# A change to a kernel

A Trainium2 kernel in raw Bass. Each change is traced through the code before it is run; then its result is given, and at the end why.

## The inputs

From the reference program:

~~~python
D_MODEL = 1024
BATCH = 1
SEQ = 512
DEPTH = 2
CHUNK = 64
N_A_LAYERS = DEPTH // 2
N_B_LAYERS = DEPTH - N_A_LAYERS
EPS = 1e-6
GLA_HEADS = 4
GLA_DK = D_MODEL // 2
GLA_DV = D_MODEL
GLA_HK = GLA_DK // GLA_HEADS
GLA_HV = GLA_DV // GLA_HEADS
GLA_GATE_RANK = 16
GLA_TAU = 16.0
GLA_IN = 2 * GLA_DK + 2 * GLA_DV + GLA_GATE_RANK
MLA_HEADS = 16
MLA_NOPE = 64
MLA_ROPE = 32
MLA_QK = MLA_NOPE + MLA_ROPE
MLA_V = 64
MLA_Q_RANK = 384
MLA_KV_RANK = 256
ROPE_THETA = 10000.0
Q_BLOCK = 128
FFN_HIDDEN = -(-8 * D_MODEL // (3 * 256)) * 256
kernel_name = 'yoco_gla_mla_hybrid'
_drawn_inputs = setup_inputs
def setup_inputs(seed: int = 0) -> dict:
    key = jax.random.key(seed)
    ks = jax.random.split(key, 24)
    f32 = jnp.float32
    na, nb = N_A_LAYERS, N_B_LAYERS
    out_scale = (2.0 * DEPTH) ** -0.5
    def w(k, shape, fan_in, scale=1.0):
        return jax.random.normal(k, shape, f32) * (scale * fan_in ** -0.5)
    def gain(k, shape):
        return 1.0 + 0.02 * jax.random.normal(k, shape, f32)
    x = jax.random.normal(ks[0], (BATCH, SEQ, D_MODEL), f32)
    start = jax.random.randint(ks[1], (BATCH, 1), 0, 4096, dtype=jnp.int32)
    positions = start + jnp.arange(SEQ, dtype=jnp.int32)[None, :]
    return {
        'x': x,
        'positions': positions,
        'a_norm': gain(ks[2], (na, D_MODEL)),
        'a_w_in': w(ks[3], (na, D_MODEL, GLA_IN), D_MODEL),
        'a_w_gate_up': w(ks[4], (na, GLA_GATE_RANK, GLA_DK), GLA_GATE_RANK),
        'a_b_gate': 0.1 * jax.random.normal(ks[5], (na, GLA_DK), f32),
        'a_out_norm': gain(ks[6], (na, GLA_HV)),
        'a_w_out': w(ks[7], (na, GLA_DV, D_MODEL), GLA_DV, out_scale),
        'b_norm': gain(ks[8], (nb, D_MODEL)),
        'b_w_dq': w(ks[9], (nb, D_MODEL, MLA_Q_RANK), D_MODEL),
        'b_q_latent_norm': gain(ks[10], (nb, MLA_Q_RANK)),
        'b_w_uq': w(ks[11], (nb, MLA_Q_RANK, MLA_HEADS * MLA_QK), MLA_Q_RANK),
        'b_q_norm': gain(ks[12], (nb, MLA_QK)),
        'b_w_out': w(ks[13], (nb, MLA_HEADS * MLA_V, D_MODEL), MLA_HEADS * MLA_V, out_scale),
        'kv_norm': gain(ks[14], (D_MODEL,)),
        'kv_w_down': w(ks[15], (D_MODEL, MLA_KV_RANK + MLA_ROPE), D_MODEL),
        'kv_latent_norm': gain(ks[16], (MLA_KV_RANK,)),
        'kv_w_up': w(ks[17], (MLA_KV_RANK, MLA_HEADS * (MLA_NOPE + MLA_V)), MLA_KV_RANK),
        'k_norm': gain(ks[18], (MLA_QK,)),
        'f_norm': gain(ks[19], (DEPTH, D_MODEL)),
        'f_w_in': w(ks[20], (DEPTH, D_MODEL, 2 * FFN_HIDDEN), D_MODEL),
        'f_w_out': w(ks[21], (DEPTH, FFN_HIDDEN, D_MODEL), FFN_HIDDEN, out_scale),
    }
def setup_inputs(seed=0):
    import zlib
    import numpy as np
    out = dict(_drawn_inputs(seed))
    spreads = {}
    factors = {'a_norm': 4.362,
     'a_b_gate': 4.104,
     'a_out_norm': 8.0,
     'b_norm': 8.0,
     'b_q_latent_norm': 8.0,
     'b_q_norm': 8.0,
     'kv_norm': 8.0,
     'kv_latent_norm': 8.0,
     'k_norm': 8.0,
     'f_norm': 5.181}
    for name, (base, spread) in spreads.items():
        noise = np.random.default_rng([zlib.crc32(name.encode()), seed]).standard_normal(out[name].shape)
        drawn = base * np.exp(spread * noise) if base else spread * noise
        out[name] = __import__('jax').numpy.asarray(drawn.astype(out[name].dtype))
    for name, factor in factors.items():
        out[name] = (out[name] * factor).astype(out[name].dtype)
    return out
~~~

## The kernel

This version passes the check below. Parts that the changes do not touch are left out, as marked.

~~~python
from contextlib import ExitStack
import numpy as np
import concourse.bass as bass
from concourse import mybir
ALU = mybir.AluOpType
ACT = mybir.ActivationFunctionType
F32 = mybir.dt.float32
F32R = mybir.dt.float32r
I32 = mybir.dt.int32
AX_X = mybir.AxisListType.X
P = 128
D = 1024
S = 512
CHUNK = 64
EPS = 1e-6
KT = D // P
NT = S // P
NCH = S // CHUNK
GH, HK, HV, GRANK, TAU = 4, 128, 256, 16, 16.0
DK, DV = GH * HK, GH * HV
MH, NOPE, ROPE, QK, MV = 16, 64, 32, 96, 64
HALF = ROPE // 2
QRANK, KVRANK = 384, 256
QT, CT = QRANK // P, KVRANK // P
THETA = 10000.0
GROUPS = 4
HG = MH // GROUPS
UNITS = HG * NT
AHEAD = 3
FF = -(-8 * D // (3 * 256)) * 256
FT = FF // P
DOWN = ((0, 6), (6, 6), (12, 5), (17, 5))
RING = 4
SLAB = 1024
NEG = -1.0e30
MAGIC = 1.5 * 2.0 ** 23
L_GL = 0
L_Q = L_GL + 1
L_K = L_Q + GH
L_V = L_K + GH
L_R = L_V + 8
L_WO = L_R + KT
L_UP1 = L_WO + KT
L_DN1 = L_UP1 + 2 * FT
L_CQ = L_DN1 + 4 * KT
L_C = L_CQ + QT
L_Q0 = L_C + 1
L_C1 = L_Q0 + 2
L_KR = L_C1 + 1
L_GRP = L_KR + 1 - 2
L_WOB = L_GRP + 4 * GROUPS
L_UP2 = L_WOB + KT
L_DN2 = L_UP2 + 2 * FT
L_END = L_DN2 + 4 * KT
T_X = 0
T_GL = T_X + KT
T_Q = T_GL + 1
T_K = T_Q + GH
T_V = T_K + GH
T_R = T_V + 8
T_WO = T_R + KT
T_UP1 = T_WO + KT
T_DN1 = T_UP1 + 2 * FT
T_CQ = T_DN1 + KT
T_C = T_CQ + QT
T_KR = T_C + CT
T_KRT = T_KR + 1
T_WOB = T_KRT + 1
T_UP2 = T_WOB + KT
T_DN2 = T_UP2 + 2 * FT
V_A, V_BG, V_AO, V_B, V_QL, V_KV, V_CL, V_F, V_QN, V_KN = 0, 8, 12, 14, 22, 25, 33, 35, 51, 52
NVEC = 53
TURN = [int(h, 16) / 2.0 ** (12 * (j + 1)) / 4.0 for j, h in enumerate(("A2F", "983", "6E4", "E44", "152"))]
PIECES = ([("q", t) for t in range(NT)] + [("kv", t) for t in range(NT)]
          + [("qt", 0), ("qt", 1), ("qt", 2), ("kt", 0), ("kt", 1), ("kt", 2), ("kt", 3), ("qt", 3)])
COUNTED = [0]
for _kind, _t in PIECES:
    COUNTED.append(COUNTED[-1] + (not (_kind in ("kv", "q") and _t == NT - 1)))
NCOUNTED = COUNTED[-1]
GROUP_SLABS = ((0, 2, HG * QK), (2, 1, HG * QK), (0, 1, HG * P), (1, 1, HG * P))
def group_slab(c):
    return GROUP_SLABS[c][1] * GROUP_SLABS[c][2]
class Links:
    def __init__(self, engine, sem):
        self.engine, self.sem, self.n, self.off = engine, sem, 0, 0
    def __call__(self, instruction):
        instruction.then_inc(self.sem, 1)
        self.n += 1
        self.engine.wait_ge(self.sem, self.off + self.n)
    def enter(self, i, per, first=0):
        self.start, self.per, self.first, self.off = self.n, per, first, (i - first) * per
    def leave(self, times):
        assert self.n - self.start == self.per, (self.n - self.start, self.per)
        self.n, self.off = self.start + self.per * times, 0
def trunk(nc, x, positions, a_norm, a_w_in, a_w_gate_up, a_b_gate, a_out_norm, a_w_out,
# ... lines 96 to 98 left out
    with ctx:
        def sb(name, shape, dt=F32, stack=ctx):
            return stack.enter_context(nc.sbuf_tensor(name, shape, dt))
        def sem(name):
            return ctx.enter_context(nc.semaphore(name))
# ... lines 104 to 107 left out
        ident = sb("ident", [P, P])
# ... lines 109 to 147 left out
        (kv_n, q_n, k_n, sq_g, rope_c, v_cur, c_h, c_l, cq_h, cq_l, kr, o_n, k_tt, q_tt, prob, prob_t) = overlay(
            "mla",
            [("kv_n", [P, NT, HG * P]), ("q_n", [P, UNITS, QK]), ("k_n", [P, UNITS, QK]), ("sq_g", [P, UNITS, QK]),
             ("rope_c", [P, 8, NT, HALF])],
            [("v_cur", [P, NT, HG, MV]), ("c_h", [P, CT, S], F32R), ("c_l", [P, CT, S], F32R),
             ("cq_h", [P, QT, S], F32R), ("cq_l", [P, QT, S], F32R), ("kr", [P, 4, NT, ROPE]), ("o_n", [P, NT, P])],
# ... lines 154 to 159 left out
        bank = [ctx.enter_context(nc.psum_tensor(f"bank{n}", [P, S], F32)) for n in range(8)]
        STAT, KV_BANKS, O_BANKS = 4, (4, 5), (6, 7)
        PT_BANK, PV_BANKS, PIECE = 4, (5, 6), 7
        FIRST_PIECES = (5, 6, 7)
        Y_BANKS = (5, 6)
        x_in, vec_in, gate_in = sem("x_in"), sem("vec_in"), sem("gate_in")
        w_in = [sem(f"w_in{n}") for n in range(RING)]
        w_hi, w_lo = sem("w_hi"), sem("w_lo")
        slab_done = sem("slab_done")
# ... lines 169 to 191 left out
        mask_rows = sem("mask_rows")
# ... lines 193 to 199 left out
        def at_least(eng, s, value):
            if not isinstance(value, int) or value > 0:
                eng.wait_ge(s, value)
        block = ctx.enter_context(nc.Block())
        @block.sync
        def _(sp):
# ... lines 206 to 208 left out
            def load(n, off, src, cols):
                k = src.shape[1]
                if not (isinstance(off, int) and n + off < RING):
                    sp.wait_ge(w_lo, n + off - RING + 1)
                sp.dma_start(w_raw[:, n % RING, 0:k * cols].rearrange("p (k c) -> p k c", c=cols), src)\
                    .then_inc(w_in[n % RING], 16)
            def by_rows(w):
                return w.rearrange("(k p) n -> p k n", p=P)
            def columns(n, w, m0, count):
                for m in range(count):
                    load(n + m, 0, by_rows(w)[:, :, (m0 + m) * P:(m0 + m + 1) * P], P)
# ... lines 220 to 229 left out
            def ffn(n_up, n_dn, layer):
                up, dn = by_rows(f_w_in[layer]), by_rows(f_w_out[layer])
                with sp.Fori(0, FT // 2) as i:
                    for c in range(4):
                        src = up[:, :, (c % 2) * FF:(c % 2 + 1) * FF]
                        load(n_up + c, 4 * i, src[:, :, bass.ts(2 * i + c // 2, P)], P)
                with sp.Fori(0, KT) as i:
                    for c, (k, kn) in enumerate(DOWN):
                        load(n_dn + c, 4 * i, dn[:, k:k + kn, bass.ts(i, P)], P)
            ffn(L_UP1, L_DN1, 0)
            columns(L_CQ, b_w_dq[0], 0, QT)
            def group_load(n, off, g, c):
                k, kn, cols = GROUP_SLABS[c]
                load(n, off, by_rows(b_w_uq[0] if c < 2 else kv_w_up)[:, k:k + kn, bass.ts(g, cols)], cols)
            columns(L_C, kv_w_down, 0, 1)
            for c in range(2):
                group_load(L_Q0 + c, 0, 0, c)
            columns(L_C1, kv_w_down, 1, 1)
            load(L_KR, 0, by_rows(kv_w_down)[:, :, KVRANK + ROPE - P:KVRANK + ROPE], P)
            for c in range(2, 4):
# ... lines 250 to 256 left out
        def _(pool):
            pool.memset(ident[:, :], 0.0).then_inc(pool_step, 1)
            pool.memset(mask[:, :], 1.0).then_inc(pool_step, 1)
            pool.memset(w_gate[:, :], 0.0).then_inc(w_gate_zero, 1)
            pool.memset(ones[:, :], 1.0)
            pool.memset(att[:, :, :], 0.0)
            for j in range(HALF):
                pool.memset(inv_freq[:, j:j + 1], float(np.float32(THETA ** (-j / HALF))))
            pool.memset(t2[:, 1, :], 1.0).then_inc(pool_step, 1)
            pool.wait_ge(pool_step, 3)
            pool.affine_select(out=ident[:, :], in_=ident[:, :], compare_op=ALU.not_equal, fill=1.0, base=0,
                               pattern=[[-1, P]], channel_multiplier=1).then_inc(pool_step, 1)
            pool.affine_select(out=mask[:, :], in_=mask[:, :], compare_op=ALU.is_ge, fill=0.0, base=0,
                               pattern=[[1, P]], channel_multiplier=-1).then_inc(pool_step, 1)
            pool.memset(t2[:, 1, :].rearrange("p (c n) -> p c n", n=CHUNK)[:, :, 0:1], 0.0).then_inc(pool_step, 1)
            pool.wait_ge(pool_step, 6)
            pool.memset(mask[0:CHUNK, CHUNK:P], 0.0).then_inc(const_done, 1)
            def lo(n, off, size):
                pool.wait_ge(w_hi, n + off + 1)
                s = n % RING
                pool.tensor_tensor(w_l[:, s, 0:size], w_raw[:, s, 0:size], w_h[:, s, 0:size].bitcast(F32),
                                   ALU.subtract).then_inc(w_lo, 1)
            def run(n, size, first, count):
                with pool.Fori(0, count // 4) as i:
                    for c in range(4):
                        lo(n + c, 4 * i, size)
            def down(n):
                with pool.Fori(0, KT) as i:
                    for c, (_, kn) in enumerate(DOWN):
                        lo(n + c, 4 * i, kn * P)
            lo(L_GL, 0, SLAB)
            run(L_Q, SLAB, 0, L_DN1 - L_Q)
            down(L_DN1)
            for n in range(L_CQ, L_GRP + 4):
                lo(n, 0, group_slab(n - L_Q0) if L_Q0 <= n < L_C1 else group_slab(n - L_GRP) if n > L_KR else SLAB)
            link = Links(pool, pool_link)
            by_head = [w[:, :, :].rearrange("p (t h) n -> p t h n", h=HG) for w in (q_n, k_n)]
            def factors(scale, h):
                return scale[:, :].rearrange("p (t h) -> p t h", h=HG)[:, :, h:h + 1]
            def query_rows(gi):
                pool.wait_ge(qsq, gi + 1)
                x1, x2 = (by_head[0][:, :, :, NOPE + j * HALF:NOPE + (j + 1) * HALF] for j in range(2))
                space = [t2[:, j // 2, (j % 2) * (S // 2):(j % 2 + 1) * (S // 2)].rearrange("p (t h n) -> p t h n", h=HG, n=HALF)
                         for j in range(4)]
                for j, x_half in enumerate((x1, x2, x1, x2)):
                    last = pool.tensor_tensor(space[j], x_half,
                                              rope_c[:, j, :, :].rearrange("p t (a n) -> p t a n", a=1).to_broadcast([P, NT, HG, HALF]),
                                              ALU.mult)
                link(last)
                pool.tensor_tensor(x1, space[0], space[1], ALU.subtract)
                link(pool.tensor_tensor(x2, space[2], space[3], ALU.add))
                pool.wait_ge(q_fac, gi + 1)
                for h in range(HG):
                    rows_ = by_head[0][:, :, h, :]
                    pool.tensor_tensor(rows_, rows_, factors(q_scale, h).to_broadcast([P, NT, QK]), ALU.mult).then_inc(q_rows, 1)
            def key_rows(gi):
                pool.wait_ge(k_fac, gi + 1)
                for h in range(HG):
                    rows_ = by_head[1][:, :, h, :]
                    pool.tensor_tensor(rows_[:, :, 0:NOPE], kv_n[:, :, h * P:h * P + NOPE],
                                       factors(k_scale, h).to_broadcast([P, NT, NOPE]), ALU.mult)
                    pool.tensor_tensor(rows_[:, :, NOPE:QK], kr[:, 1, :, :], factors(k_scale, h).to_broadcast([P, NT, ROPE]),
                                       ALU.mult).then_inc(k_rows, 1)
            with pool.Fori(0, GROUPS - 1) as g:
                link.enter(g, 2)
                query_rows(g)
# ... lines 323 to 337 left out
        def _(pe):
            def mm(o, lhs, rhs, start, stop):
                return pe.matmul(o, lhs, rhs, start=start, stop=stop)
            def mm3(o, lhs_h, lhs_l, rhs_h, rhs_l, start, stop):
                mm(o, lhs_h, rhs_l, start, False)
                mm(o, lhs_l, rhs_h, False, False)
                return mm(o, lhs_h, rhs_h, False, stop)
            def slab(n, cols):
                s = n % RING
                return [w[:, s, 0:SLAB // cols * cols].rearrange("p (k c) -> p k c", c=cols) for w in (w_h, w_l)]
            def wait_slab(n, off=0):
                pe.wait_ge(w_lo, n + off + 1)
            def wait_tile(tile, off=0):
                at_least(pe, tile_taken, tile + off - 3)
            def column_tile(n, tile, act_h, act_l, off=0, tile_off=None, parts=None, midway=None):
                tile_off = off if tile_off is None else tile_off
                wait_slab(n, off)
                wait_tile(tile, tile_off)
                wh, wl = slab(n, P)
                for k in range(KT):
# ... lines 358 to 361 left out
                    last = mm3(bank[tile % 4][:, :], wh[:, k, :], wl[:, k, :], act_h[:, k, :], act_l[:, k, :],
                               k == 0, k == KT - 1)
                last.then_inc(slab_done, 1)
            def stat_sum(s, spreads, ready, count, squares=acc, col=0):
                pe.wait_ge(ready, count)
                at_least(pe, stat_read, s)
                at_least(pe, spread_sb, spreads)
                for t in range(NT):
                    last = mm(bank[STAT][:, t:t + 1], squares[:, t * P:(t + 1) * P], ones[:, 0:1], True, True)
                last.then_inc(stat_ps, 1)
            def stat_spread(b):
                pe.wait_ge(diag_done, b + 1)
                for t in range(NT):
                    last = mm(bank[STAT][:, t * P:(t + 1) * P], ones[:, :], diag[:, t, :], True, True)
                last.then_inc(spread_ps, 1)
# ... lines 377 to 379 left out
            pe.transpose(bank[STAT][:, 0:NVEC], rows[0:NVEC, :], ident[0:NVEC, 0:NVEC])
            pe.transpose(bank[STAT][:, NVEC:NVEC + NT], pos_f[0:NT, :], ident[0:NT, 0:NT]).then_inc(vec_ps, 1)
            pe.wait_ge(x_in, 16 * NT)
            for m in range(KT):
# ... lines 384 to 403 left out
            for c in range(2):
                for j in range(4):
                    wait_slab(L_V + 4 * c + j)
                    wh, wl = slab(L_V + 4 * c + j, S)
                    for t in range(NT):
                        if j == 0:
                            wait_tile(T_V + 4 * c + t)
                        for k in range(2):
                            kk = 2 * j + k
                            last = mm3(bank[(T_V + t) % 4][:, :], a_h[:, kk, t * P:(t + 1) * P], a_l[:, kk, t * P:(t + 1) * P],
                                       wh[:, k, :], wl[:, k, :], kk == 0, kk == KT - 1)
                    last.then_inc(slab_done, 1)
            def gla_head(h):
                pe.wait_ge(g_prep, h + 1)
# ... lines 418 to 460 left out
            def project_out(n, tile, ready, count):
                with pe.Fori(0, KT // 4) as i:
                    for c in range(4):
                        column_tile(n + c, tile + c, a_h, a_l, 4 * i, parts=(ready, count - KT) if c == 0 else None)
            project_out(L_WO, T_WO, o_lo, KT)
            def ffn_up(n, tile, s, spreads, xs):
                column_tile(n, tile, b_h, b_l, parts=(x_lo, xs - KT))
                stat_sum(s, spreads, x_acc, xs)
                column_tile(n + 1, tile + 1, b_h, b_l)
                stat_spread(spreads)
                for c in (2, 3):
                    column_tile(n + c, tile + c, b_h, b_l)
                with pe.Fori(1, FT // 2) as i:
                    for c in range(4):
                        column_tile(n + c, tile + c, b_h, b_l, 4 * i)
            def ffn_down(n, tile, hidden, last_layer):
                def down_tile(m, i):
                    for c, (k0, kn) in enumerate(DOWN):
                        wait_slab(n + 4 * m + c, 16 * i)
                        wh, wl = slab(n + c, P)
                        if c == 0:
                            wait_tile(tile + m, 4 * i)
                        for k in range(kn):
                            if m == 0:
                                pe.wait_ge(f_lo, hidden - FT + k0 + k + 1)
                            last = mm3(bank[(tile + m) % 4][:, :], wh[:, k, :], wl[:, k, :], hid_h[:, k0 + k, :], hid_l[:, k0 + k, :],
                                       k0 + k == 0, k0 + k == FT - 1)
                        last.then_inc(slab_done, 1)
                def turn_back(m, i, first):
                    pe.wait_ge(tile_taken, tile + m + 4 * i + 1)
                    if not first:
                        pe.wait_ge(y_sb, m + 4 * i - 1)
                    for t in range(NT):
                        last = pe.transpose(bank[Y_BANKS[m % 2]][:, t * P:(t + 1) * P], t2[:, m % 2, t * P:(t + 1) * P], ident[:, :])
                    last.then_inc(y_ps, 1)
# ... lines 496 to 513 left out
            def piece(u, gi, dst, waiting, slabs=L_GRP):
                kind, t = PIECES[u]
                at_least(pe, piece_taken, 16 * gi + u - waiting + 1)
                if kind == "kv" or kind == "q":
                    split, kts = ((c_h, c_l), CT) if kind == "kv" else ((cq_h, cq_l), QT)
                    for c in (2, 3) if kind == "kv" else (0, 1):
# ... lines 520 to 526 left out
                        if t == NT - 1:
                            last.then_inc(slab_done, 1)
                    if t < NT - 1:
                        last.then_inc(piece_ps, 1)
                else:
                    src = k_n if kind == "kt" else q_n
                    pe.wait_ge(k_rows if kind == "kt" else q_rows, HG * gi + t + 1)
                    for j in range(NT):
                        last = pe.transpose(dst[0:QK, j * P:(j + 1) * P], src[:, HG * j + t, :], ident[:, :])
# ... lines 536 to 550 left out
            def scores(v, gi):
                h, t = v // NT % HG, v % NT
                n = 16 * gi + v
                at_least(pe, p_exp, n - NT + 1)
                if t == 0:
                    gk = 16 * (gi + v // UNITS)
                    pe.wait_ge(piece_taken, gk + 1 + max(PIECES.index(("kt", h)), PIECES.index(("qt", h))))
                mm(bank[t][:, 0:(t + 1) * P], q_tt[0:QK + NT, h, t * P:(t + 1) * P], k_tt[0:QK + NT, h, 0:(t + 1) * P], True, True)\
                    .then_inc(s_ps, 1)
            def turn(u, gi):
                h, t = divmod(u, NT)
                n = 16 * gi + u
                pe.wait_ge(p_exp, n + 1)
                at_least(pe, pt_sb[1 - u % 2], 8 * gi + (u + 1) // 2)
                for j in range(t + 1):
                    last = pe.transpose(bank[PT_BANK][:, j * P:(j + 1) * P], prob[:, t, j * P:(j + 1) * P], ident[:, :])
                last.then_inc(pt_ps, 1)
            def values(u, gi):
                h, t = divmod(u, NT)
                pe.wait_ge(pt_sb[u % 2], 8 * gi + u // 2 + 1)
                if t == 0:
                    pe.wait_ge(v_ready, HG * gi + h + 1)
                    at_least(pe, o_nat, HG * gi + h - 1)
                    if h % 2:
                        at_least(pe, ot_lo, 2 * gi + h // 2)
                for j in range(t + 1):
                    last = mm(bank[PV_BANKS[h % 2]][:, t * MV:(t + 1) * MV], prob_t[:, u % 2, j * P:(j + 1) * P], v_cur[:, j, h, :],
                              j == 0, j == t)
                last.then_inc(pv_ps, 1)
            def outputs(pair, gi):
                pe.wait_ge(o_nat, HG * gi + 2 * pair + 2)
                for t in range(NT):
                    last = pe.transpose(bank[PV_BANKS[1]][:, t * P:(t + 1) * P], o_n[:, t, :], ident[:, :])
                last.then_inc(ot_ps, 1)
            def group(gi, first, more):
                for u in range(UNITS):
                    turn(u, gi)
                    if u + AHEAD < UNITS or more:
                        scores(u + AHEAD, gi)
                    if u == 2 and not first:
                        outputs(1, gi - 1)
                    if u == 10:
                        outputs(0, gi)
                    if more:
                        piece(u, gi + 1, bank[PIECE], 1)
                    if u:
                        values(u - 1, gi)
                    elif not first:
                        values(UNITS - 1, gi - 1)
            pe.wait_ge(tile_taken, T_KRT + 1)
            pe.wait_ge(mask_rows, 3)
            for v in range(AHEAD):
                scores(v, 0)
            pe.wait_ge(stat_read, 9)
            pe.wait_ge(piece_taken, UNITS)
            group(0, True, True)
            with pe.Fori(1, GROUPS - 1) as g:
                group(g, False, True)
            group(GROUPS - 1, False, False)
            values(UNITS - 1, GROUPS - 1)
            outputs(1, GROUPS - 1)
            project_out(L_WOB, T_WOB, ot_lo, KT)
            ffn_up(L_UP2, T_UP2, 9, 7, 4 * KT)
            ffn_down(L_DN2, T_DN2, 2 * FT, True)
        @block.scalar
        def _(act):
            link = Links(act, act_step)
            def copy(o, i, **kw):
                return act.activation(o, i, ACT.Copy, **kw)
            def hi(n, off, size):
                s = n % RING
                act.wait_ge(w_in[s], 16 * (n // RING + 1) + 4 * off)
                if not (isinstance(off, int) and n + off < RING):
                    act.wait_ge(slab_done, n + off - RING + 1)
                copy(w_h[:, s, 0:size], w_raw[:, s, 0:size]).then_inc(w_hi, 1)
            def size_of(n):
                if L_DN1 <= n < L_CQ:
                    return DOWN[(n - L_DN1) % 4][1] * P
                if n >= L_DN2:
                    return DOWN[(n - L_DN2) % 4][1] * P
                if L_Q0 <= n < L_C1:
                    return group_slab(n - L_Q0)
                if L_KR < n < L_WOB:
                    return group_slab((n - L_GRP) % 4)
                return SLAB
            def hi_next(n, off=0):
                if n + RING < L_END:
                    hi(n + RING, off, size_of(n + RING))
# ... lines 639 to 646 left out
            act.dma_start(rows[V_KN:V_KN + 1, 0:NOPE], k_norm.rearrange("(a n) -> a n", a=1)[:, 0:NOPE]).then_inc(vec_in, 16)
            act.dma_start(rope_g[:, 0, :], b_q_norm[0:1, NOPE:QK].to_broadcast([P, ROPE])).then_inc(vec_in, 16)
            act.dma_start(rope_g[:, 1, :], k_norm.rearrange("(a n) -> a n", a=1)[:, NOPE:QK].to_broadcast([P, ROPE])).then_inc(vec_in, 16)
            act.wait_ge(w_gate_zero, 1)
            act.dma_start(w_gate[P - GRANK:P, :], a_w_gate_up[0]).then_inc(gate_in, 16)
            act.dma_start(pos_i[0:NT, :].bitcast(I32), positions.rearrange("b (t p) -> (b t) p", p=P)).then_inc(gate_in, 16)
            def x_tile(m, n_x, tile, gain, dst):
                act.wait_ge(tile_taken, tile + m + 1)
                copy(dst[:, m, :], x_t[:, m, :], scale=vecs[:, gain + m:gain + m + 1]).then_inc(x_hi, 1)
                at_least(act, x_acc, n_x + m - 1)
                act.activation(sq[:, m % 2, :], x_t[:, m, :], ACT.Square).then_inc(x_sq, 1)
            def spread(b, dst):
                act.wait_ge(spread_ps, b + 1)
                copy(dst[:, :], bank[STAT][:, :]).then_inc(spread_sb, 1)
# ... lines 661 to 691 left out
            def o_split(h):
                for e in range(2):
                    act.wait_ge(o_fin, 2 * h + e + 1)
                    copy(a_h[:, 2 * h + e, :], sr[:, 2 * h + e, :]).then_inc(o_hi, 1)
# ... lines 696 to 715 left out
            def project_out(n, tile, n_x, gain):
                for m in range(KT):
                    hi_next(n + m)
                    x_tile(m, n_x, tile, gain, b_h)
            project_out(L_WO, T_WO, KT, V_F)
            def ffn_up(n, tile, hidden, b):
                def pair(i, c, off, last):
                    m = hidden + 2 * i + c
                    hi_next(n + 2 * c + (2 * FT - 4 if last else 0), 0 if last else off)
                    if b is not None and c == 0 and isinstance(i, int) and i == 0:
                        spread(b, rinv_b)
                    act.wait_ge(tile_taken, tile + 4 * i + 2 * c + 1)
                    act.activation(t1[:, c, :], t1[:, c, :], ACT.Silu).then_inc(f_silu, 1)
                    hi_next(n + 2 * c + 1 + (2 * FT - 4 if last else 0), 0 if last else off)
                    act.wait_ge(f_prod, m + 1)
                    copy(hid_h[:, bass.ts(2 * i + c, 1), :] if not isinstance(i, int) else hid_h[:, 2 * i + c:2 * i + c + 1, :],
                         t2[:, c:c + 1, :]).then_inc(f_hi, 1)
# ... lines 733 to 739 left out
            def ffn_down(n, tile, n_x, gain):
                for m in range(KT):
                    for c in range(4):
                        hi_next(n + 4 * m + c)
                    if gain is not None:
                        x_tile(m, n_x, tile, gain, b_h)
                    elif m:
                        turn_back(m - 1)
            def turn_back(m):
                act.wait_ge(y_ps, m + 1)
                if m >= 2:
                    act.wait_ge(y_out[m % 2], 16 * (m // 2))
                copy(t1[:, m % 2, :], bank[Y_BANKS[m % 2]][:, :]).then_inc(y_sb, 1)
                act.wait_ge(y_sb, m + 1)
                y_cols = out.rearrange("b (t p) n -> p (b t) n", p=P)
                act.dma_start(y_cols[:, :, m * P:(m + 1) * P], t1[:, m % 2, :].rearrange("p (t n) -> p t n", n=P))\
                    .then_inc(y_out[m % 2], 16)
            ffn_up(L_UP1, T_UP1, 0, 5)
            ffn_down(L_DN1, T_DN1, 2 * KT, V_B)
            def latent(j, gain, dst, m):
                act.wait_ge(tile_taken, T_CQ + j + 1)
                copy(dst[:, m, :], t1[:, j % 2, :], scale=vecs[:, gain + m:gain + m + 1]).then_inc(c_hi, 1)
                act.wait_ge(x_acc, 3 * KT)
                at_least(act, c_acc, j - 1)
                act.activation(sq[:, j % 2, :], t1[:, j % 2, :], ACT.Square).then_inc(c_sq, 1)
            act.wait_ge(slab_done, L_CQ)
            for m in range(KT):
                copy(a_h[:, m, :], x_t[:, m, :], scale=vecs[:, V_KV + m:V_KV + m + 1]).then_inc(xb_hi, 1)
# ... lines 768 to 776 left out
            def piece(u, gi, src, first=False, last=False):
                kind, t = PIECES[u]
                if kind in ("kv", "q") and t == NT - 1:
                    act.wait_ge(slab_done, L_C1 if first and kind == "q" else L_GRP + 4 * gi + (4 if kind == "kv" else 2))
                else:
                    act.wait_ge(piece_ps, NCOUNTED * gi + COUNTED[u] + 1)
# ... lines 783 to 789 left out
                else:
                    dst, gain = (k_tt, V_KN) if kind == "kt" else (q_tt, V_QN)
                    copy(dst[0:QK, t, :], src[0:QK, :], scale=vecs[0:QK, gain:gain + 1]).then_inc(piece_taken, 1)
                if kind == "q" and t == NT - 1:
                    act.wait_ge(piece_taken, 16 * gi + u + 1)
# ... lines 795 to 810 left out
            def exps(v, gi):
                t = v % NT
                n = 16 * gi + v
                act.wait_ge(s_bias, n + 1)
                at_least(act, pt_ps, n - NT + 1)
                w = (t + 1) * P
                col = v % UNITS
                act.activation(prob[:, t, 0:w], bank[t][:, 0:w], ACT.Exp,
                               bias=stat[:, 0, col:col + 1], accum_out=stat[:, 1, col:col + 1]).then_inc(p_exp, 1)
            def turned(u, gi):
                if u % 2 == 0:
                    act.wait_ge(pt_ps, 16 * gi + u + 1)
                    at_least(act, pv_ps, 16 * gi + u - 1)
                    w = (u % NT + 1) * P
                    copy(prob_t[:, 0, 0:w], bank[PT_BANK][:, 0:w]).then_inc(pt_sb[0], 1)
            def outputs(pair, gi):
                act.wait_ge(ot_ps, 2 * gi + pair + 1)
                dst = a_h[:, 2 * gi + pair:2 * gi + pair + 1, :] if isinstance(gi, int) else a_h[:, bass.ts(2 * gi + pair, 1), :]
                copy(dst, bank[PV_BANKS[1]][:, :].rearrange("p (a n) -> p a n", a=1)).then_inc(ot_hi, 1)
            def group(gi, first, more, last=False):
                for u in range(UNITS):
                    turned(u, gi)
                    if u + AHEAD - 1 < UNITS or more:
                        exps(u + AHEAD - 1, gi)
                    if u == 2 and not first:
                        outputs(1, gi - 1)
                    if u == 10:
                        outputs(0, gi)
                    if more:
                        piece(u, gi + 1, bank[PIECE], False, last)
# ... lines 841 to 864 left out
        def _(dve):
            link = Links(dve, dve_step)
            def tt(o, a, b, op):
                return dve.tensor_tensor(o, a, b, op)
            def stt(o, a, scalar, b, op0, op1):
                return dve.scalar_tensor_tensor(out=o, in0=a, scalar=scalar, in1=b, op0=op0, op1=op1)
            def ts(o, a, s1, s2, op0, op1=None):
                if op1 is None:
                    return dve.tensor_scalar(o, a, s1, None, op0)
                return dve.tensor_scalar(o, a, s1, s2, op0, op1)
            def guess(sums, width, eps, count, signal=None):
                m, y = (nw[:, j, 0:count] for j in range(2))
                first = ts(m, sums, 1.0 / width, eps, ALU.mult, ALU.add)
                if signal is not None:
                    first.then_inc(signal[0], 1)
                    dve.wait_ge(signal[0], signal[1])
                else:
                    link(first)
                link(ts(y.bitcast(I32), m.bitcast(I32), -0.5, float(0x5f3759df), ALU.mult, ALU.add))
            def newton(count, dst=None):
                m, y, a = (nw[:, j, 0:count] for j in range(3))
                link(tt(a, y, y, ALU.mult))
                link(stt(a, a, -0.5, m, ALU.mult, ALU.mult))
                last = stt(y if dst is None else dst, a, 1.5, y, ALU.add, ALU.mult)
                if dst is None:
                    link(last)
                return last
            def x_tile(m, n_x, gain, dst_h, dst_l):
                n = n_x + m
                dve.wait_ge(x_hi, n + 1)
                stt(dst_l[:, m, :], x_t[:, m, :], vecs[:, gain + m:gain + m + 1], dst_h[:, m, :].bitcast(F32),
                    ALU.mult, ALU.subtract).then_inc(x_lo, 1)
                dve.wait_ge(x_sq, n + 1)
                if m == 0:
                    dve.tensor_copy(acc[:, :], sq[:, 0, :]).then_inc(x_acc, 1)
                else:
                    dve.wait_ge(x_acc, n)
                    tt(acc[:, :], acc[:, :], sq[:, m % 2, :], ALU.add).then_inc(x_acc, 1)
            def norm(s, row, spreads=None, width=D):
                dve.wait_ge(stat_ps, s + 1)
                guess(bank[STAT][:, 0:NT], width, EPS, NT, (stat_read, s + 1))
# ... lines 906 to 927 left out
            dve.wait_ge(spread_sb, 1)
            dve.wait_ge(slab_done, L_GL + 1)
            tt(gl_t[:, :], bank[T_GL % 4][:, :], rinv_b[:, :], ALU.mult).then_inc(tile_taken, 1)
            for h in range(GH):
# ... lines 932 to 939 left out
                stt(gt[:, h % 2, :], b_t[:, h, :], -1.0, b_t[:, h, :], ALU.mult, ALU.min).then_inc(z_abs, 1)
                dve.wait_ge(slab_done, L_Q + h + 1)
                tt(q_t[:, h, :], bank[(T_Q + h) % 4][:, :], rinv_b[:, :], ALU.mult).then_inc(tile_taken, 1)
            for h in (2, 3):
# ... lines 944 to 951 left out
            for h in range(GH):
                dve.wait_ge(slab_done, L_K + h + 1)
                tt(k_ring[:, h % 2, :], bank[(T_K + h) % 4][:, :], rinv_b[:, :], ALU.mult).then_inc(tile_taken, 1)
                dve.wait_ge(g_up, h + 1)
# ... lines 956 to 974 left out
            def drop_whole(values_, space):
                link(ts(space, values_, MAGIC, MAGIC, ALU.add, ALU.subtract))
                link(tt(values_, values_, space, ALU.subtract))
# ... lines 978 to 983 left out
            drop_whole(both, whole[:, 0:2 * n_ang])
            ts(both, both, 0.4999999, -0.4999999, ALU.min, ALU.max).then_inc(turns, 1)
            for c in range(2):
                dve.wait_ge(slab_done, L_V + 4 * c + 4)
                for t in range(NT):
                    ts(v_g[:, t, c * S:(c + 1) * S], bank[(T_V + t) % 4][:, :], r_nat[:, 0, t:t + 1], None, ALU.mult)\
                        .then_inc(tile_taken, 1)
            def o_final(h):
                dve.wait_ge(o_gated, h + 1)
                for e in range(2):
                    m = 2 * h + e
                    stt(sr[:, m, :], sr[:, m, :], vecs[:, V_AO + e:V_AO + e + 1], rinvo_b[:, :], ALU.mult, ALU.mult).then_inc(o_fin, 1)
            def o_split(h):
                for e in range(2):
                    m = 2 * h + e
                    dve.wait_ge(o_hi, m + 1)
                    tt(a_l[:, m, :], sr[:, m, :], a_h[:, m, :].bitcast(F32), ALU.subtract).then_inc(o_lo, 1)
            dve.wait_ge(trig_done, 1)
            for h in range(GH):
                for e in range(2):
                    m = 2 * h + e
                    dve.wait_ge(slab_done, L_R + m + 1)
                    at_least(dve, r_silu, m - 1)
                    tt(t1[:, m % 2, :], bank[(T_R + m) % 4][:, :], rinv_b[:, :], ALU.mult).then_inc(tile_taken, 1)
# ... lines 1008 to 1039 left out
            def project_out(n, tile, n_x, gain):
                for m in range(KT):
                    dve.wait_ge(slab_done, n + m + 1)
                    tt(x_t[:, m, :], x_t[:, m, :], bank[(tile + m) % 4][:, :], ALU.add).then_inc(tile_taken, 1)
                    x_tile(m, n_x, gain, b_h, b_l)
            project_out(L_WO, T_WO, KT, V_F)
            def ffn_up(n, tile, hidden):
                with dve.Fori(0, FT // 2) as i:
                    for c in range(2):
                        m = hidden + 2 * i + c
                        dve.wait_ge(slab_done, n + 4 * i + 2 * c + 1)
                        tt(t1[:, c, :], bank[(tile + 2 * c) % 4][:, :], rinv_b[:, :], ALU.mult).then_inc(tile_taken, 1)
                        dve.wait_ge(slab_done, n + 4 * i + 2 * c + 2)
                        tt(t2[:, c, :], bank[(tile + 2 * c + 1) % 4][:, :], rinv_b[:, :], ALU.mult).then_inc(tile_taken, 1)
                        dve.wait_ge(tile_taken, tile + 4 * i + 2 * c + 2)
                        dve.wait_ge(f_silu, m + 1)
                        tt(t2[:, c, :], t2[:, c, :], t1[:, c, :], ALU.mult).then_inc(f_prod, 1)
                        dve.wait_ge(f_hi, m + 1)
                        tt(hid_l[:, bass.ts(2 * i + c, 1), :], t2[:, c:c + 1, :], hid_h[:, bass.ts(2 * i + c, 1), :].bitcast(F32),
                           ALU.subtract).then_inc(f_lo, 1)
            def ffn_down(n, tile, n_x, gain):
                for m in range(KT):
                    dve.wait_ge(slab_done, n + 4 * m + 4)
                    ps = bank[(tile + m) % 4][:, :]
                    if gain is not None:
                        tt(x_t[:, m, :], x_t[:, m, :], ps, ALU.add).then_inc(tile_taken, 1)
                        x_tile(m, n_x, gain, b_h, b_l)
                    else:
                        if m == 0:
                            dve.wait_ge(f_hi, 2 * FT)
                        at_least(dve, y_ps, m - 1)
                        tt(t2[:, m % 2, :], x_t[:, m, :], ps, ALU.add).then_inc(tile_taken, 1)
# ... lines 1072 to 1075 left out
            ffn_down(L_DN1, T_DN1, 2 * KT, V_B)
            for m in range(KT):
                dve.wait_ge(xb_hi, m + 1)
                stt(a_l[:, m, :], x_t[:, m, :], vecs[:, V_KV + m:V_KV + m + 1], a_h[:, m, :].bitcast(F32),
                    ALU.mult, ALU.subtract).then_inc(xb_lo, 1)
            norm(6, 0, 6)
            for j, (kind, g_half, f) in enumerate([(kind, a, f) for kind in range(2) for a, f in ((0, 0), (1, 1), (0, 1), (1, 0))]):
                gains = rope_g[:, kind:kind + 1, g_half * HALF:(g_half + 1) * HALF].to_broadcast([P, NT, HALF])
                last = tt(rope_c[:, j, :, :], trig[:, f, :, :], gains, ALU.mult)
            link(last)
            dve.wait_ge(spread_sb, 7)
            def latent(j, gain, split_h, split_l, m):
                tile = T_CQ + j
                dve.wait_ge(slab_done, (L_C1 if j == QT + 1 else L_CQ + j) + 1)
                at_least(dve, c_sq, j - 1)
                tt(t1[:, j % 2, :], bank[tile % 4][:, :], rinv_b[:, :], ALU.mult).then_inc(tile_taken, 1)
                dve.wait_ge(tile_taken, tile + 1)
                dve.wait_ge(c_hi, j + 1)
                stt(split_l[:, m, :], t1[:, j % 2, :], vecs[:, gain + m:gain + m + 1], split_h[:, m, :].bitcast(F32),
                    ALU.mult, ALU.subtract).then_inc(c_lo, 1)
                dve.wait_ge(c_sq, j + 1)
                if m == 0:
                    if j:
                        dve.wait_ge(stat_ps, 8)
                    dve.tensor_copy(acc[:, :], sq[:, j % 2, :]).then_inc(c_acc, 1)
                else:
                    dve.wait_ge(c_acc, j)
                    tt(acc[:, :], acc[:, :], sq[:, j % 2, :], ALU.add).then_inc(c_acc, 1)
            for j in range(QT):
                latent(j, V_QL, cq_h, cq_l, j)
            dve.wait_ge(slab_done, L_C)
            dve.memset(q_tt[QK:QK + NT, :, :], 0.0)
            dve.memset(k_tt[QK:QK + NT, :, :], 0.0).then_inc(mask_rows, 1)
            dve.wait_ge(mask_rows, 1)
            by_tile = ident[QK:QK + NT, QK:QK + NT].rearrange("p (t a) -> p t a", a=1).to_broadcast([NT, NT, CHUNK])
            for h in range(HG):
                queries, keys = (w[QK:QK + NT, h, :].rearrange("p (t c n) -> p t c n", c=2, n=CHUNK) for w in (q_tt, k_tt))
                q_ones = dve.tensor_copy(queries[:, :, 0, :], by_tile)
                k_neg = ts(keys[:, :, 1, :], by_tile, NEG, None, ALU.mult)
                if h == HG - 1:
                    q_ones.then_inc(mask_rows, 1)
                    k_neg.then_inc(mask_rows, 1)
            sums = nw[:, 1, :]
            def query_sums(gi):
                dve.wait_ge(qsq, gi + 1)
                if isinstance(gi, int) and gi == 0:
                    dve.wait_ge(stat_nat, 1)
                else:
                    dve.wait_ge(k_fac, gi)
                dve.tensor_reduce(sums, sq_g[:, :, :], AX_X, ALU.add).then_inc(q_sum, 1)
                dve.wait_ge(q_sum, gi + 1)
            def query_factors(part):
                if part == 0:
                    guess(sums, 1.0, QK * EPS, UNITS)
                    newton(UNITS)
                else:
                    newton(UNITS)
                    newton(UNITS, q_scale[:, :]).then_inc(q_fac, 1)
            norm(7, 2, None, QRANK)
            latent(QT, V_CL, c_h, c_l, 0)
            query_sums(0)
            for part in range(2):
                query_factors(part)
            latent(QT + 1, V_CL, c_h, c_l, 1)
            dve.wait_ge(slab_done, L_KR + 1)
            tt(t1[P - ROPE:P, 1, :], bank[T_KR % 4][P - ROPE:P, :], rinv_b[P - ROPE:P, :], ALU.mult).then_inc(tile_taken, 1)
            dve.wait_ge(q_fac, 1)
            norm(8, 1, None, KVRANK)
            dve.wait_ge(kr_ps, 1)
            dve.tensor_copy(kr[:, 0, :, :], bank[T_KRT % 4][:, 0:NT * ROPE].rearrange("p (t n) -> p t n", n=ROPE)).then_inc(tile_taken, 1)
            dve.wait_ge(tile_taken, T_KRT + 1)
            link(tt(kr[:, 1, :, :], kr[:, 0, :, :], kr[:, 0, :, :], ALU.mult))
            link(dve.tensor_reduce(kr_ss[:, :], kr[:, 1, :, :], AX_X, ALU.add))
            space = [kr[:, 2 + j // 2, :, (j % 2) * HALF:(j % 2 + 1) * HALF] for j in range(4)]
            x1, x2 = kr[:, 0, :, 0:HALF], kr[:, 0, :, HALF:ROPE]
            for j, x_half in enumerate((x1, x2, x1, x2)):
                last = tt(space[j], x_half, rope_c[:, 4 + j, :, :], ALU.mult)
            link(last)
            tt(kr[:, 1, :, 0:HALF], space[0], space[1], ALU.subtract)
            link(tt(kr[:, 1, :, HALF:ROPE], space[2], space[3], ALU.add))
            def key_sums(gi):
                dve.wait_ge(ksq, gi + 1)
                if isinstance(gi, int) and gi == 0:
                    dve.wait_ge(stat_nat, 2)
                else:
                    dve.wait_ge(q_fac, gi + 1)
                dve.tensor_reduce(sums, sq_g[:, :, 0:NOPE], AX_X, ALU.add).then_inc(k_sum, 1)
                dve.wait_ge(k_sum, gi + 1)
                by_token = sums.rearrange("p (t h) -> p t h", h=HG)
                link(tt(by_token, by_token, kr_ss[:, :].rearrange("p (t a) -> p t a", a=1).to_broadcast([P, NT, HG]), ALU.add))
            def bias(v, gi):
                t = v % NT
                col = v % UNITS
                dve.wait_ge(s_ps, 16 * gi + v + 1)
                dve.tensor_reduce(stat[:, 0, col:col + 1], bank[t][:, 0:(t + 1) * P], AX_X, ALU.max, negate=True).then_inc(s_bias, 1)
            def turned(u, gi):
                if u % 2:
                    dve.wait_ge(pt_ps, 16 * gi + u + 1)
                    at_least(dve, pv_ps, 16 * gi + u - 1)
                    w = (u % NT + 1) * P
                    dve.tensor_copy(prob_t[:, 1, 0:w], bank[PT_BANK][:, 0:w]).then_inc(pt_sb[1], 1)
            def head_out(h, gi):
                dve.wait_ge(pv_ps, 16 * gi + NT * (h + 1))
                cols = slice(NT * h, NT * (h + 1))
                link(dve.reciprocal(stat[:, 2, cols], stat[:, 1, cols]))
                if h % 2 == 0:
                    at_least(dve, ot_ps, 2 * gi + h // 2)
                tt(o_n[:, :, (h % 2) * MV:(h % 2 + 1) * MV], bank[PV_BANKS[h % 2]][:, 0:NT * MV].rearrange("p (t n) -> p t n", n=MV),
                   stat[:, 2, cols].rearrange("p (t a) -> p t a", a=1).to_broadcast([P, NT, MV]), ALU.mult).then_inc(o_nat, 1)
            def outputs(pair, gi):
                dve.wait_ge(ot_hi, 2 * gi + pair + 1)
                m = 2 * gi + pair
                cut = slice(m, m + 1) if isinstance(gi, int) else bass.ts(m, 1)
                tt(a_l[:, cut, :], bank[PV_BANKS[1]][:, :].rearrange("p (a n) -> p a n", a=1), a_h[:, cut, :].bitcast(F32),
                   ALU.subtract).then_inc(ot_lo, 1)
            def take_values(h, gi):
                at_least(dve, pv_ps, 16 * (gi - 1) + NT * (h + 1))
                dve.wait_ge(piece_taken, 16 * gi + 2 * NT)
                dve.tensor_copy(v_cur[:, :, h, :], kv_n[:, :, h * P + NOPE:(h + 1) * P]).then_inc(v_ready, 1)
# ... lines 1195 to 1209 left out
            BESIDE_LINKS = (2 + 8) + (1 + 2 + 8)
# ... lines 1211 to 1246 left out
_INS = ['x', 'positions', 'a_norm', 'a_w_in', 'a_w_gate_up', 'a_b_gate', 'a_out_norm', 'a_w_out',
        'b_norm', 'b_w_dq', 'b_q_latent_norm', 'b_w_uq', 'b_q_norm', 'b_w_out',
        'kv_norm', 'kv_w_down', 'kv_latent_norm', 'kv_w_up', 'k_norm', 'f_norm', 'f_w_in', 'f_w_out']
_OUTS = [((1, S, D), 'float32')]
def kernel(**inputs):
# ... lines 1252 to 1257 left out
    for name in _INS:
        a = _np.ascontiguousarray(inputs[name])
        arrays[f"in_{name}_dram"] = a
        args.append(nc.dram_tensor(f"in_{name}_dram", a.shape, _mybir.dt.from_np(a.dtype), kind="ExternalInput").ap())
    for i, (shape, dtype) in enumerate(_OUTS):
        dt = _mybir.dt.from_np(_np.dtype(dtype))
        args.append(nc.dram_tensor(f"out_{i}_dram", shape, dt, kind="ExternalOutput").ap())
# ... lines 1265 to 1268 left out
~~~

## The check

Each version is built for the chip and then run in the instruction-level simulator with its race detector on. The run must end, and the outputs must be finite and agree with the reference within bounds. A version can fail by a data race, a semaphore race, a deadlock, NaN or inf, wrong values, a read of memory that it has not written, or a refusal by the build. The simulator fills memory that was never written with NaN and refuses most reads of bytes that still belong to an earlier tile. The race detector takes semaphore waits and drains, with what follows from them, as order. Queue order serves between TensorE's matmuls and transposes, except in the row-tile case below; on another engine it does not order a compute instruction's write after an earlier compute instruction's read, whatever the distance. It also counts as data races, when nothing orders them, two engines on one PSUM bank and 32-partition quadrant, reads included; two matmuls from different row tiles of one tiling mode into one bank and quadrant; and two Pool instructions in which different Q7 cores both read or both write the same 16 partitions, the cores being counted from each operand's start partition. A wait on an engine's compute instruction covers its earlier compute instructions. Most reads of SBUF or PSUM bytes last written under another tensor's name are refused, padding included.

## Change 1, to the kernel above

~~~diff
--- before.py
+++ after.py
@@ -288,6 +288,11 @@
             run(L_Q, SLAB, 0, L_DN1 - L_Q)
             down(L_DN1)
             for n in range(L_CQ, L_GRP + 4):
+                if n == L_C1:
+                    pool.wait_ge(slab_done, L_C)
+                    for w in (q_tt, k_tt):
+                        last = pool.memset(w[QK:QK + NT, :, :], 0.0)
+                    last.then_inc(mask_rows, 1)
                 lo(n, 0, group_slab(n - L_Q0) if L_Q0 <= n < L_C1 else group_slab(n - L_GRP) if n > L_KR else SLAB)
             link = Links(pool, pool_link)
             by_head = [w[:, :, :].rearrange("p (t h) n -> p t h n", h=HG) for w in (q_n, k_n)]
@@ -598,7 +603,7 @@
                     elif not first:
                         values(UNITS - 1, gi - 1)
             pe.wait_ge(tile_taken, T_KRT + 1)
-            pe.wait_ge(mask_rows, 3)
+            pe.wait_ge(mask_rows, 2)
             for v in range(AHEAD):
                 scores(v, 0)
             pe.wait_ge(stat_read, 9)
@@ -1103,18 +1108,6 @@
                     tt(acc[:, :], acc[:, :], sq[:, j % 2, :], ALU.add).then_inc(c_acc, 1)
             for j in range(QT):
                 latent(j, V_QL, cq_h, cq_l, j)
-            dve.wait_ge(slab_done, L_C)
-            dve.memset(q_tt[QK:QK + NT, :, :], 0.0)
-            dve.memset(k_tt[QK:QK + NT, :, :], 0.0).then_inc(mask_rows, 1)
-            dve.wait_ge(mask_rows, 1)
-            by_tile = ident[QK:QK + NT, QK:QK + NT].rearrange("p (t a) -> p t a", a=1).to_broadcast([NT, NT, CHUNK])
-            for h in range(HG):
-                queries, keys = (w[QK:QK + NT, h, :].rearrange("p (t c n) -> p t c n", c=2, n=CHUNK) for w in (q_tt, k_tt))
-                q_ones = dve.tensor_copy(queries[:, :, 0, :], by_tile)
-                k_neg = ts(keys[:, :, 1, :], by_tile, NEG, None, ALU.mult)
-                if h == HG - 1:
-                    q_ones.then_inc(mask_rows, 1)
-                    k_neg.then_inc(mask_rows, 1)
             sums = nw[:, 1, :]
             def query_sums(gi):
                 dve.wait_ge(qsq, gi + 1)
@@ -1136,6 +1129,13 @@
             query_sums(0)
             for part in range(2):
                 query_factors(part)
+            dve.wait_ge(mask_rows, 1)
+            by_tile = ident[QK:QK + NT, QK:QK + NT].rearrange("p (t a) -> p t a", a=1).to_broadcast([NT, NT, CHUNK])
+            for h in range(HG):
+                queries, keys = (w[QK:QK + NT, h, :].rearrange("p (t c n) -> p t c n", c=2, n=CHUNK) for w in (q_tt, k_tt))
+                dve.tensor_copy(queries[:, :, 0, :], by_tile)
+                last = ts(keys[:, :, 1, :], by_tile, NEG, None, ALU.mult)
+            last.then_inc(mask_rows, 1)
             latent(QT + 1, V_CL, c_h, c_l, 1)
             dve.wait_ge(slab_done, L_KR + 1)
             tt(t1[P - ROPE:P, 1, :], bank[T_KR % 4][P - ROPE:P, :], rinv_b[P - ROPE:P, :], ALU.mult).then_inc(tile_taken, 1)
~~~

### Trace

1. The diff, hunk by hunk.
- Hunk 1 (Pool): at `n == L_C1`, adds `pool.wait_ge(slab_done, L_C)` and two memsets of `q_tt` and `k_tt` on partitions `QK:QK + NT` = 96..99. Only the second increments `mask_rows`.
- Hunk 2 (TensorE): the wait before the first `scores` goes from `mask_rows >= 3` to `>= 2`.
- Hunk 3 (DVE): removes the wait on `slab_done >= L_C`, both memsets, the wait on `mask_rows >= 1` and the mask loop with its two increments.
- Hunk 4 (DVE): puts the wait on `mask_rows >= 1` and the mask loop after `query_factors`, with one increment on the last `ts`.

2. Constants. FF = 2816, FT = 22. L_Q 1, L_K 5, L_V 9, L_R 17, L_WO 25, L_UP1 33, L_DN1 77, L_CQ 109, L_C 112, L_Q0 113, L_C1 115, L_KR 116, L_GRP 115. The Pool loop runs n = 109..118, so `n == 115` is met once, after lo(109)..lo(114) are issued. `slab_done >= 112` means the matmuls of slabs 0..111 are complete.

3. Can the new Pool wait hang? `slab_done` reaches 112 after slab 111. `wait_slab(111)` needs `w_lo >= 112`, which comes from lo(111), issued before the new wait. lo(114) already waited on `w_hi >= 115`. By `hi`, slab 114 waits on `slab_done >= 114 - 4 + 1 = 111`. So one more slab is needed, and it depends on no Pool instruction after n = 114. The wait is met.

4. Can the moved DVE wait hang? `dve.wait_ge(mask_rows, 1)` now needs Pool to reach n = 115, which means `w_hi >= 115` and `slab_done >= 112`. Before that point DVE runs `query_sums(0)`, which waits on `qsq >= 1`. The printed ScalarE `piece` waits on `slab_done >= L_C1` = 115 for the first group's last q piece. TensorE reaches that count only through slab 114, so lo(114) has completed. The memsets come next in Pool's program, behind a wait already satisfied. The line that increments `qsq` is left out of `piece`. Even without it, hi(114) needs only `slab_done >= 111` and its DMA. In the other direction, Pool waits on nothing DVE produces after the new wait: `q_fac` is incremented in `query_factors(1)`, which comes before it. No cycle forms.

5. Semaphore count. The increments are now one from Pool and one from DVE, for a total of 2. The value 1 can only come from Pool, because the DVE increment follows `dve.wait_ge(mask_rows, 1)`. The value 2 needs both. The counts fit `pe.wait_ge(mask_rows, 2)`, and each wait has a single way of being met.

6. Does the single Pool increment cover the `q_tt` memset? The increment is on the `k_tt` memset. The check states that a wait on an engine's compute instruction covers its earlier compute instructions. Both memsets start at partition 96 and span 4 partitions, so counted from the start partition they belong to the same Q7 core. The Trainium skill, "GPSIMD Engine Reference", warns that consecutive Pool instructions are no barrier between different cores. That warning concerns data passed from one core to another, and here one core does both writes. The DVE writes into those rows are therefore ordered after both memsets. The same covering rule makes the last `ts` (h = 3) cover the four `tensor_copy` and the three earlier `ts` instructions. These eight write disjoint bytes: column block c = 0 of `q_tt` and c = 1 of `k_tt`, per head.

7. Pool neighbours: does the Q7-core rule fire? The memsets write partitions 96..99. Counted from the operand's start, that is the first core. The neighbours lo(114) and lo(115) write `w_l[:, s, 0:size]` over all 128 partitions from partition 0, where partitions 96..111 belong to core 6.
- For n = 114 the slot is 114 % 4 = 2, with size 384. It increments `w_lo`, but Pool never waits on `w_lo`.
- What orders it before the memsets? `slab_done >= 112` covers lo(111) and, by the covering rule, the earlier Pool instructions. It does not cover lo(112), lo(113) or lo(114).
- lo(114) waited on `w_hi >= 115`, which reaches back only to `slab_done >= 111`.
- So lo(112..114) and the two memsets are unordered Pool writes, and different cores write the same 16-partition group: core 6 in `lo`, core 0 in the memsets.
- On the far side, lo(115) waits on `w_hi >= 116`. hi(115) waits on `slab_done >= 112` and on its DMA, and neither depends on the memsets. That pair is also unordered.

8. Is the rule limited to overlapping bytes? As printed, it counts "two Pool instructions in which different Q7 cores both read or both write the same 16 partitions" and names no byte overlap. The passing kernel offers a test.
- Its full-width Pool instructions all start at partition 0, so the core-to-partition map agrees between them.
- `pool.memset(mask[0:CHUNK, CHUNK:P], 0.0)` also starts at 0.
- No printed Pool instruction in the passing code starts elsewhere. The zero rows of `w_gate` are cleared full width.
The new memsets are the first printed Pool operands with a shifted start, and the passing code shows no counter-case. `w_l` and `q_tt`/`k_tt` are different tensors. A rule that also counts two reads is not about data passing through bytes, which suggests that it applies by partition group. On the printed wording, the pair in step 7 is a race.

9. The removed wait `dve.wait_ge(slab_done, L_C)`. It guarded the overlaid memory before the first write. Pool now carries it, and DVE inherits it through `mask_rows >= 1`. The old position also followed three `latent` calls on DVE, and so the DVE and ScalarE work before them. Pool gets order behind earlier DVE and ScalarE work through `slab_done >= 112` and through `w_hi >= 115`. What `q_tt` and `k_tt` overlay, and the `parts` waits of `column_tile`, are left out. If the old tenant is `hid_h`/`hid_l`, the `ffn_down` reads on TensorE end at slab 108, and the `ffn_up` writers precede those reads through `f_lo`, so 112 covers them. No fault is printed here.

10. Legality and values. The operands are in SBUF, start at partition 96 and span 4 partitions, and a Pool memset touches no PSUM. ScalarE writes `dst[0:QK, t, :]`, partitions 0..95, which are disjoint from the mask rows. `ident` is read on DVE long after its Pool writes, at a later point than before. `scores` reads partitions 0..99, and rows 96..99 are fully written, first with zeros and then with the mask. The values are unchanged.

11. Weighing. The counts, the liveness and the values all close. The open item is steps 7 and 8: the memsets starting at partition 96 stand unordered beside the full-width `lo` writes on Pool, on every schedule. If the detector needed overlapping bytes, the version would pass, with the DVE mask writes closed by `dve.wait_ge(mask_rows, 1)`. The printed rule speaks of partitions, so a data race between Pool instructions is the narrow forecast.

Verdict before the run: it fails with a data race (chance of passing: 42 in 100).

### Result

The version failed with a data race.

~~~text
RaceCondition: Serialization hazard (Pool instruction with Q7 core 6 writing SBUF partitions 96-111 then Pool instruction with Q7 core 0 writing SBUF partitions 96-111): the earlier instruction is Pool instruction #146 and engine Pool is only synchronized with Pool instructions through #143 when the current instruction issues; two Q7 cores both reading, or both writing, the same 16 SBUF partitions at the same time can corrupt data and hang the Pool engine (seen on trn2 hardware). Make the Pool engine wait for the earlier instruction's completion before it issues the current one.
Earlier instruction:
I-468 :  PL TensorTensor wait:S[w_hi]>=115 out=[dt.float32r@w_l_set+2048:[[4096, 128], [1, 384]]] in=[dt.float32@w_raw_set+2048:[[4096, 128], [1, 384]], dt.float32@w_h_set+2048:[[4096, 128], [1, 384]]] op=AluOpType.subtract  update:S[w_lo]++1
Current instruction:
I-470 :  PL Memset wait:S[slab_done]>=112 out=[dt.float32@mla_q_tt_set+196608:[[2048, 4], [1, 2048]]] mode=Const constant=0 
~~~

## Trying a fix

Step 7 found this fault: #146, I-468, is lo(114) with core 6, and I-470 is the `q_tt` memset with core 0. This repair orders lo(114) before the memsets and, as that step also says, the memsets before lo(115).

~~~diff
--- before.py
+++ after.py
@@ -291,7 +291,9 @@
                 if n == L_C1:
                     pool.wait_ge(slab_done, L_C)
+                    pool.wait_ge(w_lo, L_C1)
                     for w in (q_tt, k_tt):
                         last = pool.memset(w[QK:QK + NT, :, :], 0.0)
                     last.then_inc(mask_rows, 1)
+                    pool.wait_ge(mask_rows, 1)
                 lo(n, 0, group_slab(n - L_Q0) if L_Q0 <= n < L_C1 else group_slab(n - L_GRP) if n > L_KR else SLAB)
             link = Links(pool, pool_link)
~~~

`w_lo` reaches 115 = L_C1 when lo(114) completes, so the memsets follow every earlier `lo`; `mask_rows >= 1` then holds lo(115) until both are done. Both waits count increments that Pool has already issued, so neither can hang, and the later DVE increment follows its own wait for 1. The remaining risk is the left-out overlay: an old tenant of `q_tt` or `k_tt` that `slab_done >= 112` does not close. That is less likely than a pass. Chance of passing: 87 in 100.

The patched version passed the check.

The patched version passed in the simulator (it was not run on a chip), and the patch cures the fault: the two Pool waits order lo(112) to lo(114), the memsets and lo(115). The wait on `mask_rows` was not tested alone. Given up is any overlap on Pool of the memsets with their `lo` neighbours; the move itself stays. The remark about an old tenant is a guess at left-out lines.

## Why change 1 failed

The rule that decides is in the check's text: two Pool instructions in which different Q7 cores both write the same 16 partitions need an order, with cores counted from each operand's start; the tensors may differ, as `w_l` and `q_tt` do. Before the change the mask rows were cleared on DVE, where this rule does not apply. The message reports corruption and Pool hangs seen on trn2; this kernel on a chip is not run.

The trace in hindsight. Step 7 decided it. One sentence of step 4 is too broad: "Pool waits on nothing DVE produces after the new wait". `query_rows` waits on `q_fac` again for each later group and `key_rows` waits on `k_fac`, but Pool issues those waits after its memsets, so the conclusion that no cycle forms stands. The result settles step 8's doubt: no byte overlap is needed. The lo(115) pair of step 7 went unreported in the failing run, which stopped at I-470; the patched version orders it through `mask_rows >= 1`. Step 4 rested in part on the left-out `qsq` increment. Step 9 rested on the left-out overlay and `parts` waits, and guessed `hid_h`/`hid_l` as the earlier tenant.

To carry over. When an instruction is put on Pool, count its Q7 cores from the start partition of each operand. Then check the Pool instructions on both sides that write a 16-partition group which it writes, or read one which it reads, in any tensor: where the cores differ, the earlier instruction must have completed, by a wait or a drain, before the later one issues.
